# A change to a kernel

A Trainium2 kernel in raw Bass. Each change is traced through the code before it is run; then its result is given, and at the end why.

## The inputs

From the reference program:

~~~python
D_MODEL = 1024
BATCH = 1
SEQ = 1024
DEPTH = 1
DEC_BATCH = 1
DEC_SEQ = 64
PAST_LEN = 2048
CHUNK = 64
D_MIX = D_MODEL
POOL_WIDTH = D_MIX // 2
POOL_WINDOWS = (2, 4, 8, 16)
N_POOL_GROUPS = len(POOL_WINDOWS)
POOL_GROUP_W = POOL_WIDTH // N_POOL_GROUPS
POOL_HIST = max(POOL_WINDOWS) - 1
HEAD_DIM = 64
N_HEADS = (D_MIX - POOL_WIDTH) // HEAD_DIM
N_KV_HEADS = 2
GQ = N_HEADS // N_KV_HEADS
ATTN_WIDTH = N_HEADS * HEAD_DIM
KV_WIDTH = N_KV_HEADS * HEAD_DIM
IN_WIDTH = POOL_WIDTH + ATTN_WIDTH + 2 * KV_WIDTH
WINDOW = 128
PREV_CHUNKS = WINDOW // CHUNK
N_EXPERTS = 64
TOP_K = 6
N_EXPERT_GROUPS = 8
TOPK_GROUPS = 4
D_EXPERT = 256
D_SHARED = 256
ROUTED_SCALE = 2.5
EXPERT_BLOCK = 128
NORM_EPS = 1e-6
kernel_name = 'streaming_pool_swa_sink_moe'
_drawn_inputs = setup_inputs
def setup_inputs(seed: int = 0) -> dict:
    key = jax.random.key(seed)
    ks = jax.random.split(key, 24)
    def nrm(k, shape, scale):
        return jax.random.normal(k, shape, jnp.float32) * scale
    kv_rows = min(WINDOW, PAST_LEN)
    return {
        'x_prompt': nrm(ks[0], (BATCH, SEQ, D_MODEL), 1.0),
        'x_sample': nrm(ks[1], (DEC_BATCH, DEC_SEQ, D_MODEL), 1.0),
        'c_prompt': nrm(ks[2], (BATCH, D_MODEL), 1.0),
        'c_sample': nrm(ks[3], (DEC_BATCH, D_MODEL), 1.0),
        'state_pool': nrm(ks[4], (DEPTH, DEC_BATCH, POOL_HIST, POOL_WIDTH), 1.0),
        'cache_k': nrm(ks[5], (DEPTH, DEC_BATCH, kv_rows, N_KV_HEADS, HEAD_DIM), 1.0),
        'cache_v': nrm(ks[6], (DEPTH, DEC_BATCH, kv_rows, N_KV_HEADS, HEAD_DIM), 1.0),
        'w_ada': nrm(ks[7], (DEPTH, D_MODEL, 6 * D_MODEL), 0.5 * D_MODEL ** -0.5),
        'b_ada': nrm(ks[8], (DEPTH, 6 * D_MODEL), 0.02),
        'norm_gains': 1.0 + nrm(ks[9], (DEPTH, 4, D_MODEL), 0.05),
        'w_in': nrm(ks[10], (DEPTH, D_MODEL, IN_WIDTH), D_MODEL ** -0.5),
        'w_pool': nrm(ks[11], (DEPTH, N_POOL_GROUPS, POOL_GROUP_W, POOL_GROUP_W), POOL_GROUP_W ** -0.5),
        'pool_scale': 1.0 + nrm(ks[12], (DEPTH, POOL_WIDTH), 0.05),
        'attn_sinks': nrm(ks[13], (DEPTH, N_HEADS), 0.5),
        'w_out': nrm(ks[14], (DEPTH, D_MIX, D_MODEL), D_MIX ** -0.5),
        'w_router': nrm(ks[15], (DEPTH, D_MODEL, N_EXPERTS), D_MODEL ** -0.5),
        'router_bias': nrm(ks[16], (DEPTH, N_EXPERTS), 0.01),
        'w_gate': nrm(ks[17], (DEPTH, N_EXPERTS, D_MODEL, D_EXPERT), D_MODEL ** -0.5),
        'w_up': nrm(ks[18], (DEPTH, N_EXPERTS, D_MODEL, D_EXPERT), D_MODEL ** -0.5),
        'w_down': nrm(ks[19], (DEPTH, N_EXPERTS, D_EXPERT, D_MODEL), D_EXPERT ** -0.5),
        'ws_gate': nrm(ks[20], (DEPTH, D_MODEL, D_SHARED), D_MODEL ** -0.5),
        'ws_up': nrm(ks[21], (DEPTH, D_MODEL, D_SHARED), D_MODEL ** -0.5),
        'ws_down': nrm(ks[22], (DEPTH, D_SHARED, D_MODEL), D_SHARED ** -0.5),
    }
def setup_inputs(seed=0):
    import zlib
    import numpy as np
    out = dict(_drawn_inputs(seed))
    spreads = {}
    factors = {'attn_sinks': 8.0}
    for name, (base, spread) in spreads.items():
        noise = np.random.default_rng([zlib.crc32(name.encode()), seed]).standard_normal(out[name].shape)
        drawn = base * np.exp(spread * noise) if base else spread * noise
        out[name] = __import__('jax').numpy.asarray(drawn.astype(out[name].dtype))
    for name, factor in factors.items():
        out[name] = (out[name] * factor).astype(out[name].dtype)
    return out
~~~

## The kernel

This version passes the check below. Parts that the changes do not touch are left out, as marked.

~~~python
from contextlib import ExitStack
# ... lines 2 to 7 stand in the diff
ALU = mybir.AluOpType
ACT = mybir.ActivationFunctionType
AX = mybir.AxisListType
P = 128
D = 1024
KD = D // P
SEQ, DEC = 1024, 64
N = SEQ + DEC
NT = -(-N // P)
ROWS = [min(P, N - P * t) for t in range(NT)]
# ... lines 18 to 21 left out
HIST = max(WINDOWS) - 1
HD = 64
# ... lines 24 to 27 left out
NE, TOPK, EG, TOPG = 64, 6, 8, 4
DE = 256
KF = DE // P
SCALE_R = 2.5
EPS = 1e-6
MAX_TILES = -(-(N * TOPK + NE * P) // P)
GROUPS, GROUP = 7, 8
# ... lines 35 to 40 stand in the diff
US = HIST + SEQ
# ... lines 42 to 47 left out
def build(nc, x_prompt, x_sample, c_prompt, c_sample, state_pool, cache_k, cache_v, w_ada, b_ada,
# ... lines 49 to 51 left out
    with ExitStack() as ctx:
        def sb(name, shape, dt=F32):
            return ctx.enter_context(nc.sbuf_tensor(name, shape, dt))
# ... lines 55 to 65 stand in the diff
        a1 = sb("a1", [P, KD, 2])
        ident = sb("ident", [P, P])
# ... lines 68 to 81 left out
        ss2 = sb("ss2", [P, NT])
        r2 = sb("r2", [P, NT])
# ... lines 84 to 87 left out
        rbias = sb("rbias", [P, NE])
        wtab = sb("wtab", [P, TAB])
# ... lines 90 to 108 stand in the diff
               (at(0, KD * 512), at(WSLOT + KD * INW, KD * 512), at(WSLOT + KD * INW + KD * 512, KD * 512),
                tr_at(0, KD * 512))]
# ... lines 111 to 116 left out
        sF = WSLOT + KD * D
        tmpf = at(sF, D)
        junkf = at(sF + D, D)
# ... lines 120 to 122 left out
        vodd = at(3 * WSLOT + NG * UL, 8 * KV).rearrange("p (t n) -> p t n", n=KV)
        assert NG * UL + 8 * KV <= WSLOT
# ... lines 125 to 130 stand in the diff
            return at(at_g[0] - n, n)
# ... lines 132 to 155 stand in the diff
        stin, ckin, stg = s_buf(PW)[0:HIST, :], s_buf(KV), s_buf(P)[0:100, :]
        at_s[0] = 0
# ... lines 158 to 167 left out
        at_h = [0]
        def h_buf(n):
# ... lines 170 to 182 stand in the diff
        gs, gm, top8, ixf = small_g(EG), small_g(EG), small_g(8), small_g(8)
# ... lines 184 to 187 left out
        ps = ctx.enter_context(nc.psum_tensor("ps", [P, 8, 512], F32))
        def bank(b):
            return ps[:, b, :]
        def pair(b):
            return ps[:, b:b + 2, :].rearrange("p b n -> p (b n)")
# ... lines 193 to 197 left out
        bg_in = sem("bg_in")
# ... lines 199 to 205 stand in the diff
        stg_t = sem("stg_t")
# ... lines 207 to 229 left out
        stored = sem("stored")
# ... lines 231 to 252 left out
        x1_s = sem("x1_s")
        ssx_s = sem("ssx_s")
        msx_s = sem("msx_s")
        sqx_s = sem("sqx_s")
        h2a_s = sem("h2a_s")
        h2_s = sem("h2_s")
        h2_st = [sem(f"h2_st{b}") for b in range(2)]
        h2t_mm = sem("h2t_mm")
        h2t_s = sem("h2t_s")
# ... lines 262 to 267 stand in the diff
        sht_mm = sem("sht_mm")
        sht_s = sem("sht_s")
        shd_mm = sem("shd_mm")
# ... lines 271 to 273 left out
        rank_mm = sem("rank_mm")
# ... lines 275 to 291 stand in the diff
        y_in = [sem(f"y_in{t}") for t in range(NT)]
# ... lines 293 to 296 left out
        fin_s = [sem("fin_even"), sem("fin_odd")]
        def chained(eng, s):
            n = [0]
            def link(ins):
                n[0] += 1
                ins.then_inc(s, 1)
                eng.wait_ge(s, n[0])
            return link
        def rows_of(prompt, sample, t):
            return prompt[0, P * t:P * (t + 1), :] if t < SEQ // P else sample[0, :, :]
        ada_view = w_ada[0].rearrange("(k p) n -> p k n", p=P)
        gate_v = w_gate[0].rearrange("e (p k) n -> e p (k n)", k=KD)
        up_v = w_up[0].rearrange("e (p k) n -> e p (k n)", k=KD)
        down_v = w_down[0].rearrange("e (k p) n -> e p k n", p=P)
# ... lines 311 to 328 left out
        def evac_group(eng, n, kind, c, a, n_):
            src = bank(n % 4)
# ... lines 331 to 342 left out
            if c < 8:
                return copy(q[:, c - 4, a:a + n_], src[:, 0:n_])
# ... lines 345 to 350 stand in the diff
            with eng.Fori(0, GROUPS) as g:
                with eng.If(g * GROUP + NE <= last):
# ... lines 353 to 357 left out
        def _(sp):
# ... lines 359 to 376 left out
            for i, (v, kind, gain_row) in enumerate(VECS):
# ... lines 378 to 380 left out
                if gain_row is not None:
                    sp.dma_start(grow, norm_gains[0, gain_row:gain_row + 1, :].to_broadcast([P, D])).then_inc(bg_in, 16)
                for k in range(KD):
# ... lines 384 to 386 left out
                    sp.dma_start(piece[m % PIECES], ada_view[:, k, D * v:D * (v + 1)]).then_inc(piece_in[m % PIECES], 16)
# ... lines 388 to 390 left out
            sp.dma_start(v_p[0, 0].rearrange("s h d -> s (h d)"), vt[:, 7, :]).then_inc(stored, 16)
            sp.dma_start(v_s[0, 0, DEC:WIN].rearrange("s h d -> s (h d)"), vt[0:DEC, 9, :]).then_inc(stored, 16)
            sp.wait_ge(proj_mm, N_PROJ)
            sp.dma_start(wo[:, 0:NG, :], w_out[0, 0:PW].rearrange("(k p) n -> p k n", p=P)).then_inc(w_out_s, 16)
            for h in range(2):
# ... lines 396 to 419 stand in the diff
            sp.wait_ge(h2t_mm, NT)
            sp.wait_ge(h2_st[0], 16 * ((NT + 1) // 2))
            sp.wait_ge(h2_st[1], 16 * (NT // 2))
            sp.wait_ge(h2_s, NT)
            load_expert(0, 1)
# ... lines 425 to 430 stand in the diff
            sp.wait_ge(tables, 1)
            load_expert(0, 2)
            sp.wait_ge(w_slot_s[0], 48)
            sp.sem_inc(w_ready, 1)
            sp.wait_ge(w_slot_s[1], 48)
            sp.sem_inc(w_ready, 1)
            sp.wait_ge(w_slot_s[2], 48)
            sp.sem_inc(w_ready, 1)
            with sp.Fori(1, NE // RING) as g:
                for s in range(RING):
                    last_of = sp.value_load(lasti[0:1, :].rearrange("a (g s) -> a s g", s=RING)[:, s, bass.ds(g - 1, 1)], min_val=0, max_val=MAX_TILES - 1)
                    sp.wait_ge(dn_mm, last_of + 1)
                    load_expert(g, s)
                    if s == 0:
                        sp.wait_ge(w_slot_s[RING - 1], g * 48)
                    else:
                        sp.wait_ge(w_slot_s[s - 1], g * 48 + 48)
# ... lines 448 to 460 stand in the diff
        def _(pool):
# ... lines 462 to 470 left out
            pool.dma_start(y_acc[N:N + P, :], x_prompt[0, 0:P, :]).then_inc(added, 16)
# ... lines 472 to 499 left out
            for n, (qc, _, _, _, _) in enumerate(CHUNKS):
                if n >= 2:
                    pool.wait_ge(sc_mm, n - 1)
                for h in range(2):
                    r = slice(64 * h, 64 * h + 64)
                    pool.tensor_copy(qbd[n % 2][r, :, r], q[r, :, qc:qc + CHUNK]).then_inc(qbd_s, 1)
# ... lines 506 to 514 stand in the diff
                    pool.wait_ge(h2t_mm, t - 1)
# ... lines 516 to 527 stand in the diff
            gather_bound, add_bound = pool.to_reg(N - 1), pool.to_reg(N + P - 1)
# ... lines 529 to 534 left out
            def scatter_add(i):
                pool.wait_ge(yw_s, i + 2)
                pool.sem_inc(pool_turn, 1)
# ... lines 538 to 547 stand in the diff
            last = pool.value_load(lasti[0:1, NE - 1:NE], min_val=NE - 1, max_val=MAX_TILES - 1)
# ... lines 549 to 554 stand in the diff
            tiles(pool, tile, last)
            scatter_add(last)
# ... lines 557 to 563 stand in the diff
            act.wait_ge(colv_s, 1)
# ... lines 565 to 567 left out
            for g in range(3):
                three = range(3 * g, 3 * g + 3)
                for t in three:
                    r = slice(0, ROWS[t])
                    act.wait_ge(x_in[t], 16)
# ... lines 573 to 602 left out
            def exps(n):
# ... lines 604 to 608 left out
                for j in range(NJ):
                    src = ps[:, 2 * (n % 2) + j // 2, 192 * (j % 2):192 * (j % 2) + nk]
                    ins = act.activation(probs[b][:, j, 0:nk], src, ACT.Exp, bias=small[:, b, 1, j:j + 1],
                                         scale=HD ** -0.5, accum_out=small[:, b, 4, j:j + 1])
# ... lines 613 to 627 left out
            def h2t_copy(t):
                act.wait_ge(h2t_mm, t + 1)
                act.activation(hT[:, :, P * t:P * t + ROWS[t]],
                               pair(4).rearrange("p (k n) -> p k n", k=KD)[:, :, 0:ROWS[t]], ACT.Copy).then_inc(h2t_s, 1)
            for t in range(NT):
# ... lines 633 to 635 left out
                    act.wait_ge(h2_s, t)
# ... lines 637 to 646 stand in the diff
            act.wait_ge(log_mm, NT)
# ... lines 648 to 653 stand in the diff
                if t >= 1:
                    act.wait_ge(sha_s, t)
                act.activation(sgs[r, :], bank(4)[r, 0:DE], ACT.Silu).then_inc(shs_s, 1)
# ... lines 657 to 695 stand in the diff
                    else:
# ... lines 697 to 700 left out
        def _(dve):
# ... lines 702 to 727 left out
            for t in range(NT):
# ... lines 729 to 732 left out
                src = pair(2 * (t % 2))
# ... lines 734 to 740 left out
            def pooling():
# ... lines 742 to 744 left out
                for g, w in enumerate(WINDOWS):
# ... lines 746 to 750 left out
                    first = slice(HIST, HIST + w - 1)
# ... lines 752 to 823 left out
            for t in range(NT):
# ... lines 825 to 829 left out
                dve.scalar_tensor_tensor(tmpf[r, :], pair(2 * (t % 2))[r, :], r1[r, t:t + 1], rowsb[r, 0, c, :],
                                         ALU.mult, ALU.mult).then_inc(res_s, 1)
                dve.wait_ge(ssx_s, t + 1)
# ... lines 833 to 840 stand in the diff
            dve.wait_ge(score_s, 1)
# ... lines 842 to 848 left out
            half = NT * EG * EG
# ... lines 850 to 902 left out
            ef = score[0:1, 0:4, :].rearrange("p t e -> p (t e)")[:, 0:TAB]
            step = NT * NE * TOPK // NE
            for a in range(0, TAB, step):
                m = min(step, TAB - a)
                past = rtmp[0:1, :].bitcast(BF16)[:, 0:m * NE].rearrange("p (i e) -> p i e", e=NE)
# ... lines 908 to 914 stand in the diff
                e = dve.value_load(etab[0:1, bass.ds(i, 1)], min_val=0, max_val=NE - 1)
                dve.scalar_tensor_tensor(oh, pos[:, bass.ds(e, 1), :].rearrange("p a t -> p t a").to_broadcast([P, NT, P]),
                                         base[:, bass.ds(i, 1)], iota1[:, :].unsqueeze(1).to_broadcast([P, NT, P]),
                                         ALU.subtract, ALU.is_equal).then_inc(oh_s, 1)
            def slots(i):
# ... lines 920 to 922 left out
                dve.tensor_reduce(wtab[:, bass.ds(i, 1)], s[:, 2:5], AX.X, ALU.add).then_inc(dstep, 1)
                dve.wait_ge(dstep, 2 * i + 1)
                dve.tensor_scalar(sl[:, 1:2], sl[:, 0:1], 0.0, padcol[:, 0:1], ALU.is_equal, ALU.mult).then_inc(dstep, 1)
                dve.wait_ge(dstep, 2 * i + 2)
                dve.scalar_tensor_tensor(itab[:, bass.ds(i, 1)], sl[:, 0:1], -1.0, sl[:, 1:2], ALU.add, ALU.add)
                dve.scalar_tensor_tensor(idxg[:, 0:1], sl[:, 0:1], -1.0, sl[:, 1:2], ALU.add, ALU.add).then_inc(idx_s, 1)
# ... lines 929 to 964 stand in the diff
                mean_eps(ss3[:, three]).then_inc(fin_ms, 1)
                dve.wait_ge(fin_sq, g + 1)
                link(dve.reciprocal(r3[:, three], r3[:, three]))
                for t in range(3 * g, 3 * g + 3):
                    r, c = slice(0, ROWS[t]), t // (SEQ // P)
                    dve.scalar_tensor_tensor(y_t(t)[r, :], y_t(t)[r, :], r3[r, t:t + 1], rowsb[r, 3, c, :],
# ... lines 971 to 977 stand in the diff
# ... lines 978 to 1124 left out
            for t in range(NT + 1):
# ... lines 1126 to 1128 left out
                    h2_t(t - 1)
# ... lines 1130 to 1154 stand in the diff
                if t >= 1:
                    pe.wait_ge(shd_mm, t)
                for k in range(KF):
                    ins = pe.transpose(bank(5)[:, P * k:P * k + ROWS[t]], acts[r, P * k:P * (k + 1)], ident[r, r])
                ins.then_inc(sht_mm, 1)
# ... lines 1160 to 1166 stand in the diff
                    pe.wait_ge(maskb_s, 1)
# ... lines 1168 to 1182 left out
            def x_t(i):
                pe.wait_ge(gathered, 16 * (i + 1))
# ... lines 1185 to 1207 stand in the diff
            pe.wait_ge(idx_s, 1)
# ... lines 1209 to 1215 stand in the diff
            last = pe.value_load(lasti[0:1, NE - 1:NE], min_val=NE - 1, max_val=MAX_TILES - 1)
            def tile(i):
# ... lines 1218 to 1222 left out
                pe.wait_ge(yw_s, i)
# ... lines 1224 to 1226 left out
            pe.wait_ge(yw_s, last + 1)
# ... lines 1228 to 1253 left out
~~~

## The check

Each version is built for the chip and then run in the instruction-level simulator with its race detector on. The run must end, and the outputs must be finite and agree with the reference within bounds. A version can fail by a data race, a semaphore race, a deadlock, NaN or inf, wrong values, a read of memory that it has not written, or a refusal by the build. The simulator fills memory that was never written with NaN and refuses most reads of bytes that still belong to an earlier tile. The race detector takes semaphore waits and drains, with what follows from them, as order. Queue order serves between TensorE's matmuls and transposes, except in the row-tile case below; on another engine it does not order a compute instruction's write after an earlier compute instruction's read, whatever the distance. It also counts as data races, when nothing orders them, two engines on one PSUM bank and 32-partition quadrant, reads included; two matmuls from different row tiles of one tiling mode into one bank and quadrant; and two Pool instructions in which different Q7 cores both read or both write the same 16 partitions, the cores being counted from each operand's start partition. A wait on an engine's compute instruction covers its earlier compute instructions. Most reads of SBUF or PSUM bytes last written under another tensor's name are refused, padding included.

## Change 1, to the kernel above

~~~diff
--- before.py
+++ after.py
@@ -2,6 +2,7 @@
 import concourse.bass as bass
 from concourse import mybir
 F32 = mybir.dt.float32
+F32R = mybir.dt.float32r
 BF16 = mybir.dt.bfloat16
 I32 = mybir.dt.int32
 U32 = mybir.dt.uint32
@@ -35,6 +36,8 @@
 assert NE + GROUPS * GROUP >= MAX_TILES
 TAB = NE + GROUPS * GROUP + 2
 RING = 4
+HIS = 2
+SBUF_AT = 16512
 PIECES = 4
 WSLOT = KD * 2 * DE + KF * D
 UL = HIST + SEQ + HIST + DEC
@@ -55,11 +58,23 @@
         def sem(name):
             return ctx.enter_context(nc.semaphore(name))
         h2_rows = nc.dram_tensor("h2_rows", (N, D), F32, kind="Internal").ap()
+        x1_rows = nc.dram_tensor("x1_rows", (N, D), F32, kind="Internal").ap()
         y_acc = nc.dram_tensor("y_acc", (N + P, D), F32, kind="Internal").ap()
-        x = sb("x", [P, NT, D])
-        rowsb = sb("rowsb", [P, 4, 2, D])
-        tr = sb("tr", [P, KD * N])
-        big = sb("big", [P, RING * WSLOT])
+        BIG, TR, XS, RW = RING * WSLOT, KD * N, NT * D, 4 * 2 * D
+        arena = sb("arena", [P, BIG + TR + XS + RW])
+        big = arena[:, 0:BIG]
+        tr = arena[:, BIG:BIG + TR]
+        xs = arena[:, BIG + TR:BIG + TR + XS]
+        rowsb = arena[:, BIG + TR + XS:BIG + TR + XS + RW].rearrange("p (a c n) -> p a c n", a=4, c=2)
+        def f32r_at(name, where, n):
+            return nc.alloc_sbuf_tensor_at(name, [P, n], F32R, offset=SBUF_AT + 4 * where)
+        lor = f32r_at("lo_ring", 0, BIG)
+        hi_gu = f32r_at("hi_gate_up", BIG + TR, (HIS - 1) * WSLOT + 2 * KD * DE)
+        hi_dn = f32r_at("hi_down", BIG + TR + 2 * KD * DE, (HIS - 1) * WSLOT + KF * D)
+        MAT = KD * DE
+        raw = [nc.alloc_sbuf_tensor_at(f"raw{m}", [P, (RING - 1) * WSLOT + MAT], F32, offset=SBUF_AT + 4 * MAT * m)
+               for m in range(3)]
+        assert WSLOT == 3 * MAT
         colv = sb("colv", [P, 100])
         sil = sb("sil", [P, KD, 2])
         mods = sb("mods", [P, 2 * KD, 2])
@@ -90,19 +105,23 @@
         itab = sb("itab", [P, TAB])
         idxg = sb("idxg", [P, 1], I32)
         idxs = sb("idxs", [P, 1], I32)
+        wcol = sb("wcol", [P, 1])
         sl = sb("sl", [P, 4])
         etab = sb("etab", [1, TAB], I32)
+        ftab = sb("ftab", [1, TAB], I32)
         lasti = sb("lasti", [1, NE], I32)
         hT = tr[:, :].rearrange("p (k n) -> p k n", k=KD)
         def tr_at(at, n):
             return tr[:, at:at + n]
         xg = tr_at(0, D)
-        xT = tr_at(D, D).rearrange("p (k n) -> p k n", k=KD)
-        yw = tr_at(2 * D, D)
-        oh = tr_at(3 * D, NT * P // 2).bitcast(BF16).rearrange("p (t s) -> p t s", t=NT)
-        sg = tr_at(4 * D, DE)
-        act_m = tr_at(4 * D + DE, DE)
-        actT_m = tr_at(4 * D + 2 * DE, DE).rearrange("p (k n) -> p k n", k=KF)
+        yw = tr_at(D, D)
+        oh = tr_at(2 * D, NT * P // 2).bitcast(BF16).rearrange("p (t s) -> p t s", t=NT)
+        sg = tr_at(3 * D, DE)
+        act_m = tr_at(3 * D + DE, DE)
+        def f32r_tiles(name, where, k):
+            return f32r_at(name, where, k * P)[:, :].rearrange("p (k n) -> p k n", k=k)
+        xTh, xTl = f32r_tiles("xTh", BIG + 4 * D, KD), f32r_tiles("xTl", BIG + 5 * D, KD)
+        aTh, aTl = f32r_tiles("aTh", BIG + 6 * D, KF), f32r_tiles("aTl", BIG + 6 * D + DE, KF)
         def at(a, n):
             return big[:, a:a + n]
         ada = [a_.rearrange("p (k n) -> p k n", k=KD) for a_ in
@@ -125,6 +144,8 @@
         wpool = at(vat + 10 * KV, NG * P).rearrange("p (g n) -> p g n", g=NG)
         assert vat + 10 * KV + NG * P <= 3 * WSLOT
         at_g = [2 * WSLOT]
+        Xh, Xl = f32r_tiles("Xh", sF + 2 * D, KD), f32r_tiles("Xl", sF + 3 * D, KD)
+        aTsh, aTsl = f32r_tiles("aTsh", BIG + TR + WSLOT, KF), f32r_tiles("aTsl", BIG + TR + WSLOT + DE, KF)
         def g_buf(n):
             at_g[0] += n
             assert at_g[0] <= sF + 2 * D
@@ -132,24 +153,21 @@
         shy = [g_buf(D), g_buf(D)]
         sgs, ups, acts = g_buf(DE), g_buf(DE), g_buf(DE)
         actTs = g_buf(KF * P).rearrange("p (k n) -> p k n", k=KF)
-        def wslot(s):
-            return at(WSLOT * s, WSLOT)
-        wsh = wslot(3)
-        def gate_up(w):
-            return w[:, 0:KD * 2 * DE].rearrange("p (m k n) -> p m k n", m=2, k=KD)
-        def down(w):
-            return w[:, KD * 2 * DE:WSLOT].rearrange("p (k n) -> p k n", k=KF)
+        def x1_t(t):
+            return at(D * t, D)
         def y_t(t):
-            return at(D * t, D)
+            return at(2 * WSLOT + D * t, D)
+        def xf(t):
+            return xs[:, WSLOT + D * (t % 3):WSLOT + D * (t % 3 + 1)]
+        assert WSLOT + 3 * D <= XS
         xb = [rowsb[:, 1 + b // 2, b % 2, :] for b in range(6)]
         rowsb_flat = rowsb[:, :, :, :].rearrange("p a c n -> p (a c n)")
         mrow = rowsb_flat[0:2, 0:2 * D]
-        scr = x[:, :, :].rearrange("p t n -> p (t n)")
         at_s = [0]
         def s_buf(n):
             at_s[0] += n
             assert at_s[0] <= NT * D
-            return scr[:, at_s[0] - n:at_s[0]]
+            return xs[:, at_s[0] - n:at_s[0]]
         piece = [s_buf(D) for _ in range(PIECES)]
         acc = [s_buf(D), s_buf(D)]
         brow, grow = s_buf(D), s_buf(D)
@@ -170,13 +188,14 @@
             at_h[0] += n
             assert at_h[0] <= 3 * 2 * D
             return hb[:, at_h[0] - n:at_h[0]]
+        score = h_buf(NT * NE).rearrange("p (t e) -> p t e", t=NT)
+        rtmp = h_buf(NT * NE * TOPK // 2)
+        g8 = rtmp[:, 2 * NT * NE:3 * NT * NE].rearrange("p (t g n) -> p t g n", t=NT, g=EG)
+        sel = h_buf(NT * NE).rearrange("p (t e) -> p t e", t=NT)
+        at_h[0] = HIS * WSLOT - XS
         wp = h_buf(NT * NE * 5 // 2).bitcast(BF16).rearrange("p (t e c) -> p t e c", t=NT, e=NE)
         pos = h_buf(NT * NE).rearrange("p (e t) -> p e t", t=NT)
-        score = h_buf(NT * NE).rearrange("p (t e) -> p t e", t=NT)
-        rtmp = h_buf(NT * NE * TOPK // 2)
-        sel = h_buf(NT * NE).rearrange("p (t e) -> p t e", t=NT)
         mask = h_buf(NT * NE).rearrange("p (t e) -> p t e", t=NT)
-        g8 = h_buf(NT * EG * 8).rearrange("p (t g n) -> p t g n", t=NT, g=EG)
         def small_g(n, k=NT):
             return g_buf(n * k).rearrange("p (t n) -> p t n", t=k)
         maskb = g_buf(NT * NE // 2).bitcast(BF16).rearrange("p (t e) -> p t e", t=NT)
@@ -199,7 +218,6 @@
         acc_s = sem("acc_s")
         mrow_s = sem("mrow_s")
         mcol_mm = sem("mcol_mm")
-        xr_in = [sem(f"xr_in{t}") for t in range(NT)]
         x_in = [sem(f"x_in{t}") for t in range(NT)]
         w_in_s = [sem(f"w_in_s{b}") for b in range(3)]
         w_out_s = sem("w_out_s")
@@ -262,6 +280,12 @@
         log_mm = sem("log_mm")
         score_s = sem("score_s")
         wsh_s = sem("wsh_s")
+        wsh_hi = sem("wsh_hi")
+        wsh_lo = sem("wsh_lo")
+        xh_s = sem("xh_s")
+        xl_s = sem("xl_s")
+        ath_s = sem("ath_s")
+        x1_st = [sem(f"x1_st{b}") for b in range(3)]
         shg_mm = sem("shg_mm")
         shs_s = sem("shs_s")
         sha_s = sem("sha_s")
@@ -275,17 +299,25 @@
         tables = sem("tables")
         w_slot_s = [sem(f"w_slot{s}") for s in range(RING)]
         w_ready = sem("w_ready")
+        round_gu = sem("round_gu")
+        round_d = sem("round_d")
+        lo_g = sem("lo_g")
+        lo_u = sem("lo_u")
+        lo_d = sem("lo_d")
         oh_s = sem("oh_s")
         slot_mm = sem("slot_mm")
         idx_s = sem("idx_s")
         gathered = sem("gathered")
         xt_mm = sem("xt_mm")
         xt_s = sem("xt_s")
+        xtl_s = sem("xtl_s")
         gu_mm = sem("gu_mm")
         silu_s = sem("silu_s")
         act_s = sem("act_s")
         at_mm = sem("at_mm")
         at_s = sem("at_s")
+        atl_s = sem("atl_s")
+        slot_col = sem("slot_col")
         dn_mm = sem("dn_mm")
         yw_s = sem("yw_s")
         added = sem("added")
@@ -345,6 +377,24 @@
             to = a if a < SEQ else SEQ + WIN
             return copy(kT[:, to:to + n_], src[:, 0:n_])
         NCH = len(CHUNKS)
+        def raw_of(e, m):
+            return raw[m][:, bass.ds((e & (RING - 1)) * WSLOT, MAT)]
+        def lo_of(e, m, n=1):
+            return lor[:, bass.ds((e & (RING - 1)) * WSLOT + m * MAT, n * MAT)]
+        def hi_of(e, m, n=1):
+            if m == 2:
+                return hi_dn[:, bass.ds((e & (HIS - 1)) * WSLOT, MAT)]
+            return hi_gu[:, bass.ds((e & (HIS - 1)) * WSLOT + m * MAT, n * MAT)]
+        def split_rest(eng, e, m):
+            return eng.tensor_tensor(lo_of(e, m), raw_of(e, m), hi_of(e, m).bitcast(F32), ALU.subtract)
+        def raw_at(m, s):
+            return raw[m][:, s * WSLOT:s * WSLOT + MAT]
+        def sh_raw(m):
+            return raw_at(m, 3)
+        def sh_lo(m):
+            return lor[:, 3 * WSLOT + m * MAT:3 * WSLOT + (m + 1) * MAT]
+        def sh_hi(m):
+            return hi_dn[:, 0:MAT] if m == 2 else hi_gu[:, m * MAT:(m + 1) * MAT]
         def tiles(eng, tile, last):
             with eng.Fori(1, NE) as i:
                 tile(i)
@@ -396,24 +446,27 @@
                 src = w_out[0, PW + 256 * h:PW + 256 * (h + 1)].rearrange("(j d) n -> d j n", d=HD)
                 sp.dma_start(wo[64 * h:64 * h + 64, NG:NG + NJ, :], src).then_inc(w_out_s, 16)
             def load_expert(g, s):
-                w = gate_up(wslot(s))
-                def of(v):
-                    return v.rearrange("(g s) p n -> s g p n", s=RING)[s, bass.ds(g, 1)].rearrange("a p n -> (a p) n")
-                sp.dma_start(w[:, 0].rearrange("p k n -> p (k n)"), of(gate_v)).then_inc(w_slot_s[s], 16)
-                sp.dma_start(w[:, 1].rearrange("p k n -> p (k n)"), of(up_v)).then_inc(w_slot_s[s], 16)
-                d = down_v.rearrange("(g s) p k n -> s g p k n", s=RING)[s, bass.ds(g, 1)]
-                sp.dma_start(down(wslot(s)), d.rearrange("a p k n -> (a p) k n"))\
-                  .then_inc(w_slot_s[s], 16)
+                for m, v in enumerate((gate_v, up_v)):
+                    src = v.rearrange("(g s) p n -> s g p n", s=RING)[s, bass.ds(g, 1)].rearrange("a p n -> (a p) n")
+                    sp.dma_start(raw_at(m, s), src).then_inc(w_slot_s[s], 16)
+                src = down_v.rearrange("(g s) p k n -> s g p k n", s=RING)[s, bass.ds(g, 1)].rearrange("a p k n -> (a p) k n")
+                sp.dma_start(raw_at(2, s).rearrange("p (k n) -> p k n", k=KF), src).then_inc(w_slot_s[s], 16)
             sp.wait_ge(pv_mm, NCH)
             sp.wait_ge(outs_st, 64)
-            for t in range(NT):
-                sp.dma_start(x[0:ROWS[t], t, :], rows_of(x_prompt, x_sample, t)).then_inc(xr_in[t], 16)
-            gu = gate_up(wsh)
-            sp.dma_start(gu[:, 0].rearrange("p k n -> p (k n)"), ws_gate[0].rearrange("(p k) n -> p (k n)", k=KD)).then_inc(wsh_s, 16)
-            sp.dma_start(gu[:, 1].rearrange("p k n -> p (k n)"), ws_up[0].rearrange("(p k) n -> p (k n)", k=KD)).then_inc(wsh_s, 16)
-            sp.dma_start(down(wsh), ws_down[0].rearrange("(k p) n -> p k n", p=P)).then_inc(wsh_s, 16)
+            for t in range(3):
+                sp.dma_start(xf(t)[0:ROWS[t], :], rows_of(x_prompt, x_sample, t)).then_inc(x_in[t], 16)
+            sp.dma_start(raw_at(0, 3), ws_gate[0].rearrange("(p k) n -> p (k n)", k=KD)).then_inc(wsh_s, 16)
+            sp.dma_start(raw_at(1, 3), ws_up[0].rearrange("(p k) n -> p (k n)", k=KD)).then_inc(wsh_s, 16)
+            sp.dma_start(raw_at(2, 3).rearrange("p (k n) -> p k n", k=KF), ws_down[0].rearrange("(k p) n -> p k n", p=P)).then_inc(wsh_s, 16)
             load_expert(0, 0)
             for t in range(NT):
+                sp.wait_ge(x1_s, t + 1)
+                sp.dma_start(x1_rows[P * t:P * t + ROWS[t], :], xf(t)[0:ROWS[t], :]).then_inc(x1_st[t % 3], 16)
+                if 1 <= t < NT - 2:
+                    u_ = t + 2
+                    sp.wait_ge(x1_st[u_ % 3], 16 * (u_ // 3))
+                    sp.wait_ge(h2a_s, t)
+                    sp.dma_start(xf(u_)[0:ROWS[u_], :], rows_of(x_prompt, x_sample, u_)).then_inc(x_in[u_], 16)
                 sp.wait_ge(h2_s, t + 1)
                 sp.dma_start(h2_rows[P * t:P * t + ROWS[t], :], h2p[t % 2][0:ROWS[t], :]).then_inc(h2_st[t % 2], 16)
             sp.wait_ge(mix_mm, NT)
@@ -425,6 +478,7 @@
             for t in range(NT):
                 sp.wait_ge(shy_s, t + 1)
                 sp.dma_start(y_acc[P * t:P * t + ROWS[t], :], shy[t % 2][0:ROWS[t], :]).then_inc(shy_st[t % 2], 16)
+            sp.wait_ge(shd_mm, NT)
             load_expert(0, 3)
             for b in range(2):
                 sp.wait_ge(shy_st[b], 16 * ((NT + 1 - b) // 2))
@@ -448,13 +502,19 @@
                     sp.sem_inc(w_ready, 1)
             sp.wait_ge(w_slot_s[RING - 1], 48 * NE // RING)
             sp.sem_inc(w_ready, 1)
+            for t in range(NT):
+                if D * t % WSLOT == 0:
+                    e = NE - RING + D * t // WSLOT
+                    last_of = sp.value_load(lasti[0:1, e:e + 1], min_val=e, max_val=MAX_TILES - 1)
+                    sp.wait_ge(dn_mm, last_of + 1)
+                sp.dma_start(x1_t(t)[0:ROWS[t], :], x1_rows[P * t:P * t + ROWS[t], :]).then_inc(y_in[t], 16)
             last = sp.value_load(lasti[0:1, NE - 1:NE], min_val=NE - 1, max_val=MAX_TILES - 1)
             sp.wait_ge(added, 16 * (last + 2))
             for t in range(NT):
                 sp.dma_start(y_t(t)[0:ROWS[t], :], y_acc[P * t:P * t + ROWS[t], :]).then_inc(y_in[t], 16)
             for t in range(NT):
                 sp.wait_ge(fin_s[t % 2], t // 2 + 1)
-                sp.dma_start(rows_of(y_prompt, y_sample, t), x[0:ROWS[t], t, :]).then_inc(stored, 16)
+                sp.dma_start(rows_of(y_prompt, y_sample, t), x1_t(t)[0:ROWS[t], :]).then_inc(stored, 16)
             sp.wait_ge(stored, 16 * (2 + NT))
             sp.wait_ge(pool_st, 32)
         @block.gpsimd
@@ -506,9 +566,9 @@
                     pool.wait_ge(qbd_s, 2 * n + h + 1)
             for t in range(NT):
                 r, c = slice(0, ROWS[t]), t // (SEQ // P)
-                pool.wait_ge(xr_in[t], 16)
+                pool.wait_ge(x_in[t], 32)
                 pool.wait_ge(res_s, t + 1)
-                pool.tensor_tensor(x[r, t, :], x[r, t, :], tmpf[r, :], ALU.add).then_inc(x1_s, 1)
+                pool.tensor_tensor(xf(t)[r, :], xf(t)[r, :], tmpf[r, :], ALU.add).then_inc(x1_s, 1)
                 pool.wait_ge(h2a_s, t + 1)
                 if t >= 2:
                     pool.wait_ge(h2_st[t % 2], 16 * (t // 2))
@@ -516,12 +576,31 @@
                 pool.tensor_tensor(h2p[t % 2][r, :].rearrange("p (k q) -> p q k", k=KD),
                                    junkf[r, :].rearrange("p (q k) -> p q k", k=KD),
                                    rowsb[r, 2, c, :].rearrange("p (q k) -> p q k", k=KD), ALU.add).then_inc(h2_s, 1)
-            for t in range(NT):
+                if t == 5:
+                    pool.wait_ge(wsh_hi, 2)
+                    pool.tensor_tensor(sh_lo(1), sh_raw(1), sh_hi(1).bitcast(F32), ALU.subtract).then_inc(wsh_lo, 1)
+            def rest(out, of, hi):
+                return pool.tensor_tensor(out, of, hi.bitcast(F32), ALU.subtract)
+            def sh_x(t):
+                r = slice(0, ROWS[t])
+                pool.wait_ge(xh_s, t + 1)
+                rest(Xl[:, :, r], hT[:, :, P * t:P * t + ROWS[t]], Xh[:, :, r]).then_inc(xl_s, 1)
+            def sh_act(t):
+                r = slice(0, ROWS[t])
+                pool.wait_ge(ath_s, t + 1)
+                rest(aTsl[:, :, r], actTs[:, :, r], aTsh[:, :, r]).then_inc(sht_s, 1)
+            sh_x(0)
+            for t in range(NT):
+                r = slice(0, ROWS[t])
+                if t >= 1:
+                    sh_act(t - 1)
                 pool.wait_ge(shs_s, 2 * (t + 1))
                 if t >= 1:
                     pool.wait_ge(sht_mm, t)
-                pool.tensor_tensor(acts[0:ROWS[t], :], sgs[0:ROWS[t], :], ups[0:ROWS[t], :], ALU.mult)\
-                    .then_inc(sha_s, 1)
+                pool.tensor_tensor(acts[r, :], sgs[r, :], ups[r, :], ALU.mult).then_inc(sha_s, 1)
+                if t + 1 < NT:
+                    sh_x(t + 1)
+            sh_act(NT - 1)
             for b in range(2):
                 pool.wait_ge(shy_st[b], 16 * ((NT + 1 - b) // 2))
             pool.wait_ge(added, 16)
@@ -538,10 +617,15 @@
                 pool.indirect_dma_start(out=y_acc, out_offset=bass.IndirectOffsetOnAxis(ap=idxs[:, 0:1], axis=0),
                                         in_=yw, in_offset=None, bounds_check=add_bound,
                                         compute_op=ALU.add).then_inc(added, 16)
+            def up_rest(e):
+                pool.wait_ge(round_gu, 2 * e + 2)
+                split_rest(pool, e, 1).then_inc(lo_u, 1)
             pool.wait_ge(shd_mm, NT)
             pool.memset(xg, 0.0).then_inc(uz_s, 1)
             pool.wait_ge(uz_s, 3)
             gather(0)
+            up_rest(0)
+            up_rest(1)
             pool.wait_ge(xt_mm, 1)
             gather(1)
             pool.wait_ge(tables, 1)
@@ -549,6 +633,10 @@
             pool.wait_ge(xt_mm, 2)
             gather(2)
             def tile(i):
+                f = pool.value_load(ftab[0:1, bass.ds(i, 1)], min_val=0, max_val=2)
+                e = pool.value_load(etab[0:1, bass.ds(i, 1)], min_val=0, max_val=NE - 1)
+                with pool.If(f > 1):
+                    up_rest(e + 1)
                 pool.wait_ge(xt_mm, i + 2)
                 gather(i + 2)
                 scatter_add(i - 1)
@@ -557,7 +645,7 @@
             for t in range(0, NT, 2):
                 r = slice(0, ROWS[t])
                 pool.wait_ge(fin_g, t + 1)
-                pool.tensor_tensor(x[r, t, :], x[r, t, :], y_t(t)[r, :], ALU.add).then_inc(fin_s[0], 1)
+                pool.tensor_tensor(x1_t(t)[r, :], x1_t(t)[r, :], y_t(t)[r, :], ALU.add).then_inc(fin_s[0], 1)
         @block.scalar
         def _(act):
             link = chained(act, achain)
@@ -637,10 +725,13 @@
                 act.activation(junkf[r, :], pair(2 * (t % 2))[r, :], ACT.Square, accum_out=ss1[r, t:t + 1]).then_inc(ssm_s, 1)
                 if t >= 1:
                     h2t_copy(t - 1)
+                if 3 <= t < 6:
+                    act.wait_ge(wsh_s, 48)
+                    act.activation(sh_hi(t - 3), sh_raw(t - 3), ACT.Copy).then_inc(wsh_hi, 1)
                 act.wait_ge(msm_s, t + 1)
                 act.activation(r1[r, t:t + 1], ss1[r, t:t + 1], ACT.Sqrt).then_inc(sqm_s, 1)
                 act.wait_ge(x1_s, t + 1)
-                act.activation(junkf[r, :], x[r, t, :], ACT.Square, accum_out=ss2[r, t:t + 1]).then_inc(ssx_s, 1)
+                act.activation(junkf[r, :], xf(t)[r, :], ACT.Square, accum_out=ss2[r, t:t + 1]).then_inc(ssx_s, 1)
                 act.wait_ge(msx_s, t + 1)
                 act.activation(r2[r, t:t + 1], ss2[r, t:t + 1], ACT.Sqrt).then_inc(sqx_s, 1)
             h2t_copy(NT - 1)
@@ -648,6 +739,12 @@
             act.wait_ge(misc_ev, 3)
             act.activation(score[:, 0:8, :], bank(6).rearrange("p (t e) -> p t e", e=NE), ACT.Sigmoid)
             act.activation(score[0:DEC, 8, :], bank(7)[0:DEC, 0:NE], ACT.Sigmoid).then_inc(score_s, 1)
+            def round_x(t):
+                r = slice(0, ROWS[t])
+                if t >= 1:
+                    act.wait_ge(shg_mm, t)
+                    act.wait_ge(xl_s, t)
+                act.activation(Xh[:, :, r], hT[:, :, P * t:P * t + ROWS[t]], ACT.Copy).then_inc(xh_s, 1)
             def sh_silu(t):
                 r = slice(0, ROWS[t])
                 act.wait_ge(shg_mm, t + 1)
@@ -657,39 +754,79 @@
                 act.activation(ups[r, :], bank(4)[r, DE:2 * DE], ACT.Copy).then_inc(shs_s, 1)
             def sh_tail(t):
                 r = slice(0, ROWS[t])
-                act.wait_ge(sht_mm, t + 1)
-                act.activation(actTs[:, :, r], bank(5)[:, 0:DE].rearrange("p (k n) -> p k n", k=KF)[:, :, r], ACT.Copy)\
-                    .then_inc(sht_s, 1)
                 act.wait_ge(shd_mm, t + 1)
                 if t >= 2:
                     act.wait_ge(shy_st[t % 2], 16 * (t // 2))
                 act.activation(shy[t % 2][r, :], pair(0)[r, :], ACT.Copy).then_inc(shy_s, 1)
-            for t in range(NT):
+            def at_copy(t):
+                r = slice(0, ROWS[t])
+                act.wait_ge(sht_mm, t + 1)
+                src = bank(5)[:, 0:DE].rearrange("p (k n) -> p k n", k=KF)[:, :, r]
+                act.activation(actTs[:, :, r], src, ACT.Copy)
+                act.activation(aTsh[:, :, r], src, ACT.Copy).then_inc(ath_s, 1)
+            act.wait_ge(h2_st[0], 16 * ((NT + 1) // 2))
+            act.wait_ge(h2_st[1], 16 * (NT // 2))
+            for b in range(3):
+                act.wait_ge(x1_st[b], 16 * 3)
+            round_x(0)
+            for t in range(NT):
+                if t >= 1:
+                    at_copy(t - 1)
                 sh_silu(t)
+                if t + 1 < NT:
+                    round_x(t + 1)
                 if t >= 1:
                     sh_tail(t - 1)
+            at_copy(NT - 1)
             sh_tail(NT - 1)
+            def round_gate_up(e):
+                act.wait_ge(w_ready, e + 1)
+                for m in range(2):
+                    act.activation(hi_of(e, m), raw_of(e, m), ACT.Copy).then_inc(round_gu, 1)
+            def round_down(e):
+                act.activation(hi_of(e, 2), raw_of(e, 2), ACT.Copy).then_inc(round_d, 1)
             def xt_copy(i):
                 act.wait_ge(xt_mm, i + 1)
-                act.activation(xT, pair(0).rearrange("p (k n) -> p k n", k=KD), ACT.Copy).then_inc(xt_s, 1)
+                act.activation(xTh, pair(0).rearrange("p (k n) -> p k n", k=KD), ACT.Copy).then_inc(xt_s, 1)
             def silu_of(i):
                 act.wait_ge(gu_mm, i + 1)
                 act.activation(sg, bank(4)[:, 0:DE], ACT.Silu).then_inc(silu_s, 1)
+            def at_copy(i):
+                act.wait_ge(at_mm, i + 1)
+                act.activation(aTh, bank(5)[:, 0:DE].rearrange("p (k n) -> p k n", k=KF), ACT.Copy).then_inc(at_s, 1)
+            def y_of(i):
+                act.wait_ge(slot_col, i + 1)
+                act.wait_ge(dn_mm, i + 1)
+                act.activation(yw, pair(2), ACT.Copy, scale=wcol[:, 0:1]).then_inc(yw_s, 1)
+            act.wait_ge(tables, 1)
+            act.wait_ge(shd_mm, NT)
+            round_gate_up(0)
             xt_copy(0)
+            round_gate_up(1)
+            round_down(0)
             silu_of(0)
             xt_copy(1)
-            act.wait_ge(tables, 1)
             last = act.value_load(lasti[0:1, NE - 1:NE], min_val=NE - 1, max_val=MAX_TILES - 1)
             def tile(i):
+                f = act.value_load(ftab[0:1, bass.ds(i, 1)], min_val=0, max_val=2)
+                e = act.value_load(etab[0:1, bass.ds(i, 1)], min_val=0, max_val=NE - 1)
+                at_copy(i - 1)
+                with act.If(f > 1):
+                    round_gate_up(e + 1)
+                with act.If(f > 0):
+                    round_down(e)
                 act.wait_ge(gu_mm, i + 1)
                 act.wait_ge(act_s, i)
                 act.activation(sg, bank(4)[:, 0:DE], ACT.Silu).then_inc(silu_s, 1)
                 xt_copy(i + 1)
+                y_of(i - 1)
             tiles(act, tile, last)
+            at_copy(last)
+            y_of(last)
             for g in range(3):
                 for t in range(3 * g, 3 * g + 3):
                     r = slice(0, ROWS[t])
-                    act.wait_ge(y_in[t], 16)
+                    act.wait_ge(y_in[t], 32)
                     ins = act.activation(pair(4)[r, :], y_t(t)[r, :], ACT.Square, accum_out=ss3[r, t:t + 1])
                     if t < 3 * g + 2:
                         link(ins)
@@ -833,8 +970,12 @@
                 mean_eps(ss2[r, t:t + 1]).then_inc(msx_s, 1)
                 dve.wait_ge(sqx_s, t + 1)
                 link(dve.reciprocal(r2[r, t:t + 1], r2[r, t:t + 1]))
-                dve.scalar_tensor_tensor(junkf[r, :], x[r, t, :], r2[r, t:t + 1], rowsb[r, 1, c, :],
+                dve.scalar_tensor_tensor(junkf[r, :], xf(t)[r, :], r2[r, t:t + 1], rowsb[r, 1, c, :],
                                          ALU.mult, ALU.mult).then_inc(h2a_s, 1)
+                if t in (4, 6):
+                    m = t - 4
+                    dve.wait_ge(wsh_hi, m + 1)
+                    dve.tensor_tensor(sh_lo(m), sh_raw(m), sh_hi(m).bitcast(F32), ALU.subtract).then_inc(wsh_lo, 1)
             dve.wait_ge(h2_s, NT)
             dve.wait_ge(log_mm, NT)
             dve.memset(score[:, 8, :], 0.0).then_inc(misc_ev, 2)
@@ -908,7 +1049,13 @@
                 link(dve.tensor_tensor(past, cnt[0:1, :].unsqueeze(1).to_broadcast([1, m, NE]),
                                        base[0:1, a:a + m].unsqueeze(2).to_broadcast([1, m, NE]), ALU.is_le))
                 link(dve.tensor_reduce(ef[:, a:a + m], past, AX.X, ALU.add))
-            dve.tensor_scalar(etab[:, :], ef, float(NE - 1), None, ALU.min).then_inc(tables, 1)
+            link(dve.tensor_scalar(ef, ef, float(NE - 1), None, ALU.min))
+            first = rtmp[0:1, 0:TAB]
+            link(dve.memset(first[:, 0:1], 1.0))
+            link(dve.tensor_tensor(first[:, 1:TAB], ef[:, 1:TAB], ef[:, 0:TAB - 1], ALU.is_gt))
+            link(dve.tensor_scalar(rtmp[0:1, TAB:2 * TAB], ef, float(NE - 1), 1.0, ALU.is_lt, ALU.add))
+            dve.tensor_tensor(ftab[:, :], first, rtmp[0:1, TAB:2 * TAB], ALU.mult)
+            dve.tensor_copy(etab[:, :], ef).then_inc(tables, 1)
             dve.wait_ge(tables, 1)
             dve.wait_ge(shd_mm, NT)
             def one_hot(i):
@@ -929,36 +1076,58 @@
             def act_of(i):
                 dve.wait_ge(silu_s, i + 1)
                 dve.tensor_tensor(act_m, sg, bank(4)[:, DE:2 * DE], ALU.mult).then_inc(act_s, 1)
-            def at_copy(i):
-                dve.wait_ge(at_mm, i + 1)
-                dve.tensor_copy(actT_m, bank(5)[:, 0:DE].rearrange("p (k n) -> p k n", k=KF)).then_inc(at_s, 1)
-            def y_of(i):
-                dve.wait_ge(dn_mm, i + 1)
-                dve.tensor_copy(idxs[:, 0:1], itab[:, bass.ds(i, 1)])
-                dve.tensor_scalar(yw, pair(2), wtab[:, bass.ds(i, 1)], None, ALU.mult).then_inc(yw_s, 1)
+            def gate_rest(e):
+                dve.wait_ge(round_gu, 2 * e + 1)
+                split_rest(dve, e, 0).then_inc(lo_g, 1)
+            def down_rest(e):
+                dve.wait_ge(round_d, e + 1)
+                split_rest(dve, e, 2).then_inc(lo_d, 1)
+            def xt_rest(i):
+                dve.wait_ge(xt_s, i + 1)
+                dve.tensor_tensor(xTl, pair(0).rearrange("p (k n) -> p k n", k=KD), xTh.bitcast(F32), ALU.subtract)\
+                    .then_inc(xtl_s, 1)
+            def at_rest(i):
+                dve.wait_ge(at_s, i + 1)
+                dve.tensor_tensor(aTl, bank(5)[:, 0:DE].rearrange("p (k n) -> p k n", k=KF), aTh.bitcast(F32), ALU.subtract)\
+                    .then_inc(atl_s, 1)
+            def slot_columns(i):
+                dve.tensor_copy(wcol[:, 0:1], wtab[:, bass.ds(i, 1)])
+                dve.tensor_copy(idxs[:, 0:1], itab[:, bass.ds(i, 1)]).then_inc(slot_col, 1)
             dve.sem_inc(yw_s, 1)
             one_hot(0)
             slots(0)
+            gate_rest(0)
+            xt_rest(0)
             one_hot(1)
             dve.wait_ge(gathered, 16)
             slots(1)
+            gate_rest(1)
+            down_rest(0)
             one_hot(2)
             act_of(0)
+            xt_rest(1)
             dve.wait_ge(gathered, 32)
             slots(2)
             last = dve.value_load(lasti[0:1, NE - 1:NE], min_val=NE - 1, max_val=MAX_TILES - 1)
             def tile(i):
-                at_copy(i - 1)
+                f = dve.value_load(ftab[0:1, bass.ds(i, 1)], min_val=0, max_val=2)
+                e = dve.value_load(etab[0:1, bass.ds(i, 1)], min_val=0, max_val=NE - 1)
+                at_rest(i - 1)
                 one_hot(i + 2)
+                with dve.If(f > 1):
+                    gate_rest(e + 1)
                 act_of(i)
+                xt_rest(i + 1)
                 dve.wait_ge(gathered, 16 * (i + 2))
                 slots(i + 2)
                 dve.wait_ge(added, 16 * i)
-                y_of(i - 1)
+                slot_columns(i - 1)
+                with dve.If(f > 0):
+                    down_rest(e)
             tiles(dve, tile, last)
-            at_copy(last)
+            at_rest(last)
             dve.wait_ge(added, 16 * (last + 1))
-            y_of(last)
+            slot_columns(last)
             for g in range(3):
                 three = slice(3 * g, 3 * g + 3)
                 dve.wait_ge(fin_ss, g + 1)
@@ -971,7 +1140,7 @@
                                              ALU.mult, ALU.mult).then_inc(fin_g, 1)
                     if t % 2:
                         dve.wait_ge(fin_g, t + 1)
-                        dve.tensor_tensor(x[r, t, :], x[r, t, :], y_t(t)[r, :], ALU.add).then_inc(fin_s[t % 2], 1)
+                        dve.tensor_tensor(x1_t(t)[r, :], x1_t(t)[r, :], y_t(t)[r, :], ALU.add).then_inc(fin_s[t % 2], 1)
         @block.tensor
         def _(pe):
             pe.wait_ge(const_pool, 1)
@@ -1130,25 +1299,29 @@
                 if t >= 2:
                     logits(t - 2)
             logits(NT - 1)
-            def swiglu_in(xt, w, cols):
-                gu = gate_up(w)
+            def passes(out, at_h, at_l, w_h, w_l, k, first, last):
+                pe.matmul(out, at_h[:, k, :], w_h, start=first, stop=False)
+                pe.matmul(out, at_h[:, k, :], w_l, start=False, stop=False)
+                return pe.matmul(out, at_l[:, k, :], w_h, start=False, stop=last)
+            def swiglu_in(xh, xl, wh, wl):
+                gh, gl = [w.rearrange("p (m k n) -> p m k n", m=2, k=KD) for w in (wh, wl)]
                 for k in range(KD):
-                    ins = pe.matmul(bank(4)[0:cols, :], xt[:, k, :], gu[:, :, k, :], start=(k == 0), stop=(k == KD - 1))
+                    ins = passes(bank(4), xh, xl, gh[:, :, k, :], gl[:, :, k, :], k, k == 0, k == KD - 1)
                 return ins
-            def swiglu_out(b, at_, w, cols):
-                d = down(w)
+            def swiglu_out(b, ah, al, wh, wl):
                 for half in range(2):
+                    c = slice(512 * half, 512 * half + 512)
+                    dh, dl = [w.rearrange("p (k n) -> p k n", k=KF) for w in (wh, wl)]
                     for k in range(KF):
-                        ins = pe.matmul(bank(b + half)[0:cols, :], at_[:, k, 0:cols], d[:, k, 512 * half:512 * half + 512],
-                                        start=(k == 0), stop=(k == KF - 1))
+                        ins = passes(bank(b + half), ah, al, dh[:, k, c], dl[:, k, c], k, k == 0, k == KF - 1)
                 return ins
-            pe.wait_ge(wsh_s, 48)
+            pe.wait_ge(wsh_lo, 3)
+            at_lo = 3 * WSLOT
             def sh_out(t):
-                r = slice(0, ROWS[t])
                 pe.wait_ge(sht_s, t + 1)
                 if t >= 1:
                     pe.wait_ge(shy_s, t)
-                swiglu_out(0, actTs, wsh, ROWS[t]).then_inc(shd_mm, 1)
+                swiglu_out(0, aTsh, aTsl, hi_dn[:, 0:MAT], lor[:, at_lo + 2 * MAT:at_lo + 3 * MAT]).then_inc(shd_mm, 1)
             def sh_t(t):
                 r = slice(0, ROWS[t])
                 pe.wait_ge(sha_s, t + 1)
@@ -1160,7 +1333,8 @@
             for t in range(NT):
                 if t >= 1:
                     sh_t(t - 1)
-                swiglu_in(hT[:, :, P * t:P * t + ROWS[t]], wsh, ROWS[t]).then_inc(shg_mm, 1)
+                pe.wait_ge(xl_s, t + 1)
+                swiglu_in(Xh, Xl, hi_gu[:, 0:2 * MAT], lor[:, at_lo:at_lo + 2 * MAT]).then_inc(shg_mm, 1)
                 if t >= 1:
                     sh_out(t - 1)
                 if t == 6:
@@ -1185,23 +1359,24 @@
                 for k in range(KD):
                     ins = pe.transpose(pair(0)[:, P * k:P * (k + 1)], xg[:, P * k:P * (k + 1)], ident[:, :])
                 ins.then_inc(xt_mm, 1)
-            def ring_slot(i):
-                e = pe.value_load(etab[0:1, bass.ds(i, 1)], min_val=0, max_val=NE - 1)
-                return e, (e & (RING - 1)) * WSLOT
+            def expert(i):
+                return pe.value_load(etab[0:1, bass.ds(i, 1)], min_val=0, max_val=NE - 1)
             def expert_in(i):
-                e, o = ring_slot(i)
-                pe.wait_ge(w_ready, e + 1)
-                pe.wait_ge(xt_s, i + 1)
-                swiglu_in(xT, big[:, bass.ds(o, WSLOT)], P).then_inc(gu_mm, 1)
+                e = expert(i)
+                pe.wait_ge(lo_g, e + 1)
+                pe.wait_ge(lo_u, e + 1)
+                pe.wait_ge(xtl_s, i + 1)
+                swiglu_in(xTh, xTl, hi_of(e, 0, 2), lo_of(e, 0, 2)).then_inc(gu_mm, 1)
             def act_t(i):
                 pe.wait_ge(act_s, i + 1)
                 for k in range(KF):
                     ins = pe.transpose(bank(5)[:, P * k:P * (k + 1)], act_m[:, P * k:P * (k + 1)], ident[:, :])
                 ins.then_inc(at_mm, 1)
             def expert_out(i):
-                e, o = ring_slot(i)
-                pe.wait_ge(at_s, i + 1)
-                swiglu_out(2, actT_m, big[:, bass.ds(o, WSLOT)], P).then_inc(dn_mm, 1)
+                e = expert(i)
+                pe.wait_ge(lo_d, e + 1)
+                pe.wait_ge(atl_s, i + 1)
+                swiglu_out(2, aTh, aTl, hi_of(e, 2), lo_of(e, 2)).then_inc(dn_mm, 1)
             pe.wait_ge(tables, 1)
             pe.wait_ge(shy_s, NT)
             slots(0)
@@ -1209,7 +1384,6 @@
             slots(1)
             x_t(0)
             expert_in(0)
-            pe.wait_ge(xt_s, 1)
             x_t(1)
             pe.wait_ge(idx_s, 2)
             slots(2)
~~~

### Trace

1. Hunks in order.
   - F32R, HIS=2 and SBUF_AT are added.
   - One `arena` replaces x, rowsb, tr and big. F32R aliases `lor`, `hi_gu`, `hi_dn` and F32 aliases `raw0..2` lie over it.
   - `wcol` and `ftab` are added, and the tr tiles move. `Xh/Xl` and `aTsh/aTsl` are added.
   - `x1_t`, `y_t` and `xf` are defined. The h_buf order changes, and g8 moves inside rtmp.
   - Semaphores are added for rounding, remainders and x1 stores.
   - SP streams x through three `xf` slots and reloads x1 at the end.
   - Pool, ACT and DVE gain split work for the shared expert and the routed experts. `yw` and the activation copy move to ACT.
   - The DVE tail builds `ftab`. The DVE prologue is reordered around new remainder ops.
   - PE runs three passes per matmul and waits on lo_*, xtl_s and atl_s.

2. Layout in words. WSLOT = 8·512 + 2·1024 = 6144, BIG = 24576, TR = 8704, XS = 9216.
   - hi slot 0 is xs 0..6144. Slot 1 is xs 6144..9216 plus rowsb 0..3072.
   - xf is xs 6144..9216.
   - score, rtmp and sel take 576 + 1728 + 576 = 2880, which fits below 3072. wp, pos and mask run from 3072 to 5664, within 6144.
   - Does hi slot 1 overwrite score or rtmp too early? ACT waits `tables` before `round_gate_up(1)`, and the last DVE use of ef comes before that increment. This closes.

3. Names. Weights arrive by DMA as `raw{m}` and are read as `raw{m}`. `split_rest` writes `lor` over the same bytes, and PE reads `lor` and `hi_*`. Each reader uses its writer's name. For tile 8 `Xh[:, :, 0:64]` is rewritten, while columns 64..127 keep tile 7's data under the same name.

4. x streaming. For u_ = 3, SP at t = 1 waits `x1_st[0] >= 16` and `h2a_s >= 1`, so xf(0) is stored and read. The last, u_ = 8 at t = 6, waits `x1_st[2] >= 32` (tiles 2 and 5) and h2a_s 6 (tile 5). `x_in[t]` reaches 32 with both loads. ACT waits `x1_st` 48 on all three before aTsh lands in xf's bytes.

5. Shared expert, t = 0 and 1. ACT `round_x(0)` gives xh_s 1, Pool gives xl_s 1, PE gives shg_mm 1, and ACT gives shs_s 2. Pool's acts give sha_s 1, PE transposes (sht_mm 1), ACT `at_copy(0)` gives ath_s 1, and Pool gives sht_s 1, then sh_out(0). Each wait names something already issuable. For wsh_lo, DVE at t = 4 needs wsh_hi 1 (ACT t = 3), Pool at t = 5 needs 2, and DVE at t = 6 needs 3. This closes.

6. Routed start, which is the riskiest order. PE's printed order is: `slots(0)`, `pe.wait_ge(idx_s, 1)`, `slots(1)`, `x_t(0)`, `expert_in(0)`, `x_t(1)`, `pe.wait_ge(idx_s, 2)`, `slots(2)`. ACT's is: `round_gate_up(0)`, `xt_copy(0)`, `round_gate_up(1)`, `round_down(0)`, `silu_of(0)`, `xt_copy(1)`. DVE's is: `one_hot(0)`, `slots(0)`, `gate_rest(0)`, `xt_rest(0)`, `one_hot(1)`, wait gathered 16, `slots(1)`.

7. Running it by hand.
   - DVE `one_hot(0)` gives oh_s 1. PE `slots(0)` runs, and DVE `slots(0)` gives idx_s 1. Pool gathers tile 0, gathered 16.
   - ACT rounds expert 0 once w_ready is 1, so round_gu is 2. DVE `gate_rest(0)` passes on 1.
   - DVE `xt_rest(0)` then executes `dve.wait_ge(xt_s, 1)`. xt_s 1 comes from ACT `xt_copy(0)`, which waits `xt_mm >= 1`. xt_mm 1 comes from PE `x_t(0)`, and that stands after PE `slots(1)`.

8. Can PE `slots(1)` run without `one_hot(1)`? Its body is in omitted lines. It is the matmul that turns `oh` into slot columns: DVE increments oh_s in each one_hot, and oh is a single buffer. Tile 1's one-hot is written only by DVE `one_hot(1)`, so the passing kernel has to wait oh_s 2 there. The old DVE order issued `one_hot(1)` straight after `slots(0)`, before anything that needed x_t(0). In the new order `one_hot(1)` is behind `xt_rest(0)`.
   The cycle is: DVE xt_rest(0) → ACT xt_copy(0) → PE x_t(0) → PE slots(1) → DVE one_hot(1) → DVE xt_rest(0). Each queue issues in order, and the Trainium skill describes the VectorE and ScalarE queues as strict FIFO, so nothing steps round it.

9. Could xt_s already be at 1 from elsewhere? Its only printed increment is in `xt_copy`. Could xt_mm? It is incremented only at the end of x_t. Neither has another source, so the cycle stays closed.

10. The steady loop for comparison. DVE tile(i) does `one_hot(i + 2)` before `xt_rest(i + 1)`, and the second prologue round does `one_hot(2)` before `xt_rest(1)`. Only the first round has the reverse order.

11. Remaining places.
    - In tile i with f = 2, `round_gate_up(e+1)` follows `at_copy(i-1)`, whose at_mm wait covers PE's gate/up reads of e-1. `round_down(e)` reuses e-2's slot, and tile i-1's `y_of(i-2)` waited `dn_mm >= i-1`.
    - For expert 3, w_ready 4 needs dn_mm of expert 0's last tile, which is finished when expert 2 begins.
    - At the end, x1_t covers slots 0 and 1 (t = 0 waits expert 60, t = 6 waits 61). y_t covers slots 2 and 3 after every add. y_in is awaited at 32.

12. Weighing. The base offset 16512 and the SBUF total rest partly on omitted lines, and nothing printed contradicts them. The wait cycle at the routed prologue occurs on every schedule, before any expert result exists. The forecast is a hang in which DVE, ACT and PE stop on xt_s, xt_mm and oh_s.

Verdict before the run: it deadlocks (chance of passing: 5 in 100).

### Result

The version deadlocked.

~~~text
DeadlockException: Deadlock detected!
simulate(): machine quiescent with 13 timeline(s) still parked — deadlock:
  Core 0: PE waits for DVE, DVE waits for ACT, ACT waits for PE.
  The program has branches, so an instruction said to be still to come may never run.
  Core 0: PE is stuck at I-6271 (FusedRegOps, just before kernel.py:1354): oh_s (Sem218) is 1 and must be >= 2. DVE I-2822 (TensorScalarPtr, kernel.py:1063) would add 1, but comes 5 instructions after I-2812, where DVE is stuck; 3 more instructions would add to it.
  Core 0: DVE is stuck at I-2812 (TensorTensor, kernel.py:1087): xt_s (Sem223) is 0 and must be >= 1. ACT I-1499 (Activation, kernel.py:790) would add 1, but ACT is stuck at 
~~~

## Trying a fix

Step 8 found this cycle. PE's missing `oh_s` 2 is `one_hot(1)`, five instructions behind DVE's stop in `xt_rest(0)`, where `xt_s` is 0; ACT's wait is cut off. `one_hot(1)` must precede `xt_rest(0)`, matching the later rounds that step 10 lists.

~~~diff
--- before.py
+++ after.py
@@ -1098,6 +1098,6 @@
             slots(0)
             gate_rest(0)
+            one_hot(1)
             xt_rest(0)
-            one_hot(1)
             dve.wait_ge(gathered, 16)
             slots(1)
~~~

With `oh_s` at 2, PE runs `slots(1)` and `x_t(0)`, ACT copies, and `xt_rest(0)` finds `xt_s` 1. `one_hot(1)` still follows `slots(0)`, which likely waits for PE's read of `oh`; no count or space changes. `gate_rest(0)` needs only ACT's first rounding, so it closes no new cycle. The routed loop and the final reload have not run yet and could hide a race or a wrong value, but their printed waits close. Chance of passing: 77 in 100.

The patched version passed the check.

The run confirms the cycle and its cure: `one_hot(1)` no longer waits behind a product of PE's later `x_t(0)`, and no wait is added. The patched version was not run on a chip. The cause's "must precede" is too strong: PE issuing `x_t(0)` ahead of `slots(1)` would also break this cycle. The routed split stays.

## Why change 1 failed

Each queue stops at its first unmet wait, as the code and the message show. Before the change DVE went from `slots(0)` straight to `one_hot(1)`, and nothing ahead of it needed `x_t(0)`, so PE could issue `slots(1)` first.

A chip would hang too (not run): the Trainium skill's page on debugging hangs names unsatisfiable semaphore waits as a cause, and each engine runs its own instruction stream.

The trace in hindsight. The forecast was right, and by the true cause. Steps 6 to 9 decided it, and they hold. In step 1 the word "reordered" is wrong for the DVE prologue: the calls that were there keep their order, and the remainder calls are inserted between them. Step 8 inferred the `oh_s` wait from the left-out body of `slots`, and the message bears it out. Step 2 places `score`, `rtmp` and `sel` from the start of `rowsb`, which depends on a left-out line for `hb`. The doubt in step 12 about the base offset and the SBUF total did not stop the build. The patched version, which differs only in the order of `one_hot(1)` and `xt_rest(0)`, passed the check, so the check found no second fault behind the first.

To carry over. When an added instruction on one engine waits for a product of another engine's queue, list what stands before that product's source in the queue, follow those waits and the source's own through every further engine's queue (here from ACT to PE), and check whether any of them needs a later instruction of the waiting engine, the prologue rounds separately from the loop.
